# A change to a kernel

A Trainium2 kernel in Tile. Each change is traced through the code before it is run; then its result is given, and at the end why.

## The reference

~~~python
import math
import jax, jax.numpy as jnp
from jax import lax
import numpy as np
D_MODEL = 1024
BATCH = 1
SEQ = 2048
DEPTH = 1
GRID_W = 64
MIX_WIDTH = 2 * D_MODEL
HG_WIDTH = MIX_WIDTH // 2
HG_HEAD_DIM = 128
HG_HEADS = HG_WIDTH // HG_HEAD_DIM
HG_CHUNK = 32
NA_WIDTH = MIX_WIDTH - HG_WIDTH
NA_HEAD_DIM = 64
NA_HEADS = NA_WIDTH // NA_HEAD_DIM
NA_ROWS_MAX = 8
NA_KC = 16
NA_SPAN = 2 * NA_KC
IN_COLS = 5 * HG_WIDTH + 4 * NA_WIDTH
ADA_COLS = 3 * D_MODEL
DEEPNORM_ALPHA = (2 * DEPTH) ** 0.25
DEEPNORM_BETA = (8 * DEPTH) ** -0.25
LN_EPS = 1e-5
RMS_EPS = 1e-6
kernel_name = "hymba_hgrn2_natten_deepnorm_encoder"
def _layernorm(x):
    xf = x.astype(jnp.float32)
    mu = jnp.mean(xf, axis=-1, keepdims=True)
    var = jnp.mean(jnp.square(xf - mu), axis=-1, keepdims=True)
    return (xf - mu) * lax.rsqrt(var + LN_EPS)
def _rmsnorm(x, g):
    xf = x.astype(jnp.float32)
    return xf * lax.rsqrt(jnp.mean(jnp.square(xf), axis=-1, keepdims=True) + RMS_EPS) * g.astype(jnp.float32)
def _hgrn2_lower_bounds(lb_logits):
    p = jax.nn.softmax(lb_logits.astype(jnp.float32), axis=0)
    cs = jnp.cumsum(p, axis=0)
    return cs - cs[0:1]
def _hgrn2_chunk_scan(q, k, v, log_f):
    B, H, S, DK = q.shape
    DV = v.shape[-1]
    C = HG_CHUNK
    N = S // C
    q, k, log_f = (t.reshape(B, H, N, C, DK) for t in (q, k, log_f))
    v = v.reshape(B, H, N, C, DV)
    b = jnp.cumsum(log_f, axis=3)
    b_mid = b[:, :, :, C // 2 - 1:C // 2]
    b_last = b[:, :, :, C - 1:]
    scores = jnp.einsum('bhntd,bhnsd->bhnts', q * jnp.exp(b - b_mid), k * jnp.exp(b_mid - b))
    lower_tri = jnp.tril(jnp.ones((C, C), dtype=bool))
    scores = jnp.where(lower_tri, scores, 0.0)
    o_intra = jnp.einsum('bhnts,bhnsv->bhntv', scores, v)
    q_inter = q * jnp.exp(b)
    k_end = k * jnp.exp(b_last - b)
    decay = jnp.exp(b_last[:, :, :, 0])
    def step(state, xs):
        qc, kc, vc, dc = xs
        o = jnp.einsum('bhtd,bhdv->bhtv', qc, state)
        state = dc[..., None] * state + jnp.einsum('bhtd,bhtv->bhdv', kc, vc)
        return state, o
    xs = tuple(jnp.moveaxis(t, 2, 0) for t in (q_inter, k_end, v, decay))
    _, o_inter = lax.scan(step, jnp.zeros((B, H, DK, DV), q.dtype), xs)
    o = o_intra + jnp.moveaxis(o_inter, 0, 2)
    return o.reshape(B, H, S, DV)
def _hgrn2_branch(q_in, i_in, zf_fw, zf_bw, g_in, lb_fw, lb_bw, norm_g):
    B, S, _ = q_in.shape
    def heads(t):
        return t.astype(jnp.float32).reshape(B, S, HG_HEADS, HG_HEAD_DIM).transpose(0, 2, 1, 3)
    q = heads(q_in)
    v = heads(i_in)
    def direction(z, lb, flip):
        f = heads(lb + (1.0 - lb) * jax.nn.sigmoid(z.astype(jnp.float32)))
        qq, vv = q, v
        if flip:
            f, qq, vv = (jnp.flip(t, axis=2) for t in (f, q, v))
        o = _hgrn2_chunk_scan(qq, 1.0 - f, vv, jnp.log(f))
        return jnp.flip(o, axis=2) if flip else o
    o = direction(zf_fw, lb_fw, False) + direction(zf_bw, lb_bw, True)
    o = _rmsnorm(o.transpose(0, 2, 1, 3), norm_g).reshape(B, S, HG_WIDTH)
    return o.astype(g_in.dtype) * jax.nn.silu(g_in)
def _neighbourhood_attention(q, k, v, rpb):
    B, H, R, W, dh = q.shape
    KR = min(NA_ROWS_MAX, R)
    nqb = W // NA_KC
    qc = jnp.arange(W)
    cs = jnp.clip(qc - NA_KC // 2, 0, W - NA_KC)
    ks = jnp.minimum(cs[::NA_KC], W - NA_SPAN)
    key_cols = ks[:, None] + jnp.arange(NA_SPAN)
    qcols = qc.reshape(nqb, NA_KC)
    cs_b = cs.reshape(nqb, NA_KC)
    kc3 = key_cols[:, None, :]
    col_mask = (kc3 >= cs_b[:, :, None]) & (kc3 < cs_b[:, :, None] + NA_KC)
    col_off = jnp.clip(kc3 - qcols[:, :, None] + NA_KC - 1, 0, 2 * NA_KC - 2)
    col_bias = rpb.astype(jnp.float32)[:, :, col_off]
    scale = NA_HEAD_DIM ** -0.5
    def one_row(r):
        rs = jnp.clip(r - KR // 2, 0, R - KR)
        k_rows = lax.dynamic_slice_in_dim(k, rs, KR, axis=2)
        v_rows = lax.dynamic_slice_in_dim(v, rs, KR, axis=2)
        k_blk = jnp.take(k_rows, key_cols, axis=3)
        v_blk = jnp.take(v_rows, key_cols, axis=3)
        q_row = lax.dynamic_index_in_dim(q, r, axis=2, keepdims=False).reshape(B, H, nqb, NA_KC, dh)
        s = jnp.einsum('bhjqd,bhrjcd->bhjqrc', q_row, k_blk).astype(jnp.float32) * scale
        row_off = rs + jnp.arange(KR) - r + NA_ROWS_MAX - 1
        bias = jnp.take(col_bias, row_off, axis=1).transpose(0, 2, 3, 1, 4)
        s = jnp.where(col_mask[:, :, None, :], s + bias[None], -jnp.inf)
        p = jax.nn.softmax(s.reshape(B, H, nqb, NA_KC, KR * NA_SPAN), axis=-1)
        p = p.reshape(B, H, nqb, NA_KC, KR, NA_SPAN).astype(v.dtype)
        o = jnp.einsum('bhjqrc,bhrjcd->bhjqd', p, v_blk)
        return o.reshape(B, H, W, dh)
    return lax.map(one_row, jnp.arange(R))
def setup_inputs(seed: int = 0) -> dict:
    key = jax.random.key(seed)
    ks = jax.random.split(key, 12)
    f32 = jnp.float32
    x = jax.random.normal(ks[0], (BATCH, SEQ, D_MODEL), f32)
    c = jax.random.normal(ks[1], (BATCH, D_MODEL), f32)
    ada_w = jax.random.normal(ks[2], (DEPTH, D_MODEL, ADA_COLS), f32) * D_MODEL ** -0.5
    ada_b = jax.random.normal(ks[3], (DEPTH, ADA_COLS), f32) * 0.02
    w_in = jax.random.normal(ks[4], (DEPTH, D_MODEL, IN_COLS), f32) * D_MODEL ** -0.5
    lb_logits = jax.random.normal(ks[5], (2, DEPTH, HG_WIDTH), f32)
    hg_norm_g = 1.0 + 0.02 * jax.random.normal(ks[6], (DEPTH, HG_HEAD_DIM), f32)
    rpb = jax.random.normal(ks[7], (DEPTH, NA_HEADS, 2 * NA_ROWS_MAX - 1, 2 * NA_KC - 1), f32) * 0.1
    w_out = jax.random.normal(ks[8], (DEPTH, MIX_WIDTH, D_MODEL), f32) * (MIX_WIDTH ** -0.5 * DEEPNORM_BETA)
    ln_g = 1.0 + 0.02 * jax.random.normal(ks[9], (DEPTH, D_MODEL), f32)
    ln_b = 0.02 * jax.random.normal(ks[10], (DEPTH, D_MODEL), f32)
    return {"x": x, "c": c, "ada_w": ada_w, "ada_b": ada_b, "w_in": w_in, "lb_logits": lb_logits,
            "hg_norm_g": hg_norm_g, "rpb": rpb, "w_out": w_out, "ln_g": ln_g, "ln_b": ln_b}
def reference(x, c, ada_w, ada_b, w_in, lb_logits, hg_norm_g, rpb, w_out, ln_g, ln_b):
    B, S, D = x.shape
    R = S // GRID_W
    lb_fw_all = _hgrn2_lower_bounds(lb_logits[0])
    lb_bw_all = _hgrn2_lower_bounds(lb_logits[1])
    c_act = jax.nn.silu(c)
    split_pts = np.cumsum([HG_WIDTH] * 5 + [NA_WIDTH] * 3).tolist()
    def na_heads(t):
        return t.reshape(B, R, GRID_W, NA_HEADS, NA_HEAD_DIM).transpose(0, 3, 1, 2, 4)
    for l in range(DEPTH):
        mod = c_act @ ada_w[l] + ada_b[l]
        shift, scale, gate = jnp.split(mod, 3, axis=-1)
        h = (_layernorm(x) * (1.0 + scale[:, None, :]) + shift[:, None, :]).astype(x.dtype)
        proj = h @ w_in[l]
        q_h, i_h, zf_fw, zf_bw, g_h, q_n, k_n, v_n, g_n = jnp.split(proj, split_pts, axis=-1)
        y_hg = _hgrn2_branch(q_h, i_h, zf_fw, zf_bw, g_h, lb_fw_all[l], lb_bw_all[l], hg_norm_g[l])
        o_na = _neighbourhood_attention(na_heads(q_n), na_heads(k_n), na_heads(v_n), rpb[l])
        o_na = o_na.transpose(1, 0, 3, 2, 4).reshape(B, S, NA_WIDTH)
        y_na = o_na * jax.nn.silu(g_n)
        y = jnp.concatenate([y_hg, y_na], axis=-1) @ w_out[l]
        z = DEEPNORM_ALPHA * x + gate[:, None, :] * y
        x = (_layernorm(z) * ln_g[l] + ln_b[l]).astype(x.dtype)
    return x
_drawn_inputs = setup_inputs
def setup_inputs(seed=0):
    import zlib
    import numpy as np
    out = dict(_drawn_inputs(seed))
    spreads = {}
    factors = {'ada_b': 4.584, 'hg_norm_g': 68.912, 'rpb': 62.222, 'ln_g': 22.032, 'ln_b': 23.242}
    for name, (base, spread) in spreads.items():
        noise = np.random.default_rng([zlib.crc32(name.encode()), seed]).standard_normal(out[name].shape)
        drawn = base * np.exp(spread * noise) if base else spread * noise
        out[name] = __import__('jax').numpy.asarray(drawn.astype(out[name].dtype))
    for name, factor in factors.items():
        out[name] = (out[name] * factor).astype(out[name].dtype)
    return out
~~~

## The kernel

This version passes the check below. Parts that the changes do not touch are left out, as marked.

~~~python
import math
from contextlib import ExitStack, contextmanager
from itertools import chain
import concourse.bass as bass
import concourse.tile as tile
from concourse import mybir
from concourse.masks import make_identity
from concourse._compat import with_exitstack
F32 = mybir.dt.float32
F32R = mybir.dt.float32r
U32 = mybir.dt.uint32
AF = mybir.ActivationFunctionType
ALU = mybir.AluOpType
PSUM = bass.MemoryType.PSUM
D = 1024
SEQ = 2048
P = 128
KT = D // P
HALF = 1024
GRP = 512
NHEAD = 8
NPAIR = 8
GW = 64
# ... lines 24 to 27 left out
PRI = 1500
RMS_EPS = 1e-6
KS = (0, 8, 24, 32)
WR = 4
AHEAD = 10
@with_exitstack
def body(ctx: ExitStack, tc: tile.TileContext, t):
    nc = tc.nc
    dve, act, pool, pe = nc.vector, nc.scalar, nc.gpsimd, nc.tensor
    dma = nc.sync.dma_start
# ... lines 38 to 41 left out
    hp = main.enter_context(tc.tile_pool(name="hp", bufs=1))
    wp = main.enter_context(tc.tile_pool(name="wp", bufs=2))
# ... lines 44 to 46 left out
    def psum_phase(name, psb, pmap={}):
        with tc.tile_pool(name="p" + name, bufs=1, space=PSUM, reuse_waits="tile") as q:
# ... lines 49 to 51 left out
    def phase(name, bufs, smap={}):
        with tc.tile_pool(name=name, bufs=1, reuse_waits="tile") as p:
            cur.update(pool=p, bufs=bufs, smap=smap)
            yield
    def dram(name, shape, dt=F32):
        if name in t:
            return t[name]
        return nc.dram_tensor(name, shape, dt, kind="Internal").ap()
    yq = [dram(f"yq{i}", (16, P, 512)) for i in range(4)]
    part_d = dram("part_d", (12, P, 512))
    gate_d = dram("gate_d", (8, P))
    c_d = dram("c_d", (D,))
    hs = [dram(f"hs{k}", (P, 2, HALF)) for k in range(KT)]
# ... lines 65 to 72 stand in the diff
    tedge = dram("tedge", (NPAIR, 3, 16, 15, 2, 32))
    tint = dram("tint", (NPAIR, 3, 16, 22, 2, 32))
    cnt = [0]
    def nm(s):
        cnt[0] += 1
        return f"{s}_{cnt[0]}"
    def tl(tag, dt=F32, shape=None):
        if tag in cur["smap"]:
            tag = cur["smap"][tag]
            return sh.tile([P, 512], dt, tag=tag, name=nm(tag), bufs=SH[tag])
        return cur["pool"].tile([P, 512] if shape is None else shape, dt, tag=tag, name=nm(tag), bufs=cur["bufs"].get(tag, 1))
    def y_store(i, tok, yv, dma=dma):
# ... lines 85 to 88 left out
    def ps(tag="mx"):
        if tag == "pj":
            return pp.tile([P, 512], F32, tag=tag, name=nm("pj"))
        tag = cur["map"].get(tag, tag)
        return cur["psum"].tile([P, 512], F32, tag=tag, name=nm("ps"), bufs=cur["ps"][tag])
# ... lines 94 to 107 left out
    mod = {}
# ... lines 109 to 114 left out
        act.activation(r, c8, AF.Exp, scale=-1.0)
# ... lines 116 to 133 left out
    def gate_load(m):
        if m == 0:
            mod["h"] = [short(), short()]
            for i in range(2):
                dma(mod["h"][i], c_d[i * 512:(i + 1) * 512].rearrange("(o n) -> o n", o=1).to_broadcast([P, 512]))
        mod[m] = [tl("x"), tl("x")]
        for i in range(2):
            dma(mod[m][i], t["ada_g"][m][:, i * 512:(i + 1) * 512])
    def gate_sum(m):
        at = adab[:, 16 + m:17 + m]
        for i, dst in enumerate((gsum[:, m:m + 1], gatec[:, m:m + 1])):
            w = mod[m][i]
            pinned(dve.tensor_tensor_reduce(w, w, mod["h"][i], scale=1.0, scalar=at, op0=ALU.mult, op1=ALU.add, accum_out=dst))
            at = dst
        if m == KT - 1:
            dma(gate_d.rearrange("m p -> p m"), gatec)
# ... lines 150 to 155 left out
        act.activation(dst, l, AF.Exp, scale=-0.5)
# ... lines 157 to 161 left out
        xs = []
# ... lines 163 to 169 left out
    def x_stat(mv, xs, i, pin=lambda x: x):
        st = cp.tile([P, 2, 6], F32, tag="bnst", name=nm("bnst"), bufs=4)
        for a in range(2):
            pin(dve.bn_stats(st[:, a, :], xs[i][a]))
        dve.bn_aggr(mv[:, i, :], st)
    def x_rates(mv):
        r = cp.tile([P, 4], F32, tag="xr", name=nm("xr"), bufs=2)
        rstd_of(r, mv[:, :, 1])
        b = cp.tile([P, 4], F32, tag="xb", name=nm("xb"), bufs=2)
        dve.scalar_tensor_tensor(b, mv[:, :, 0], -1.0, r, op0=ALU.mult, op1=ALU.mult)
        return mv, r, b
    def x_mv():
        return cp.tile([P, 4, 2], F32, tag="xmv", name=nm("xmv"), bufs=2)
    def x_stats(xs, pin=lambda x: x):
        mv = x_mv()
        for i in range(4):
            x_stat(mv, xs, i, pin)
        return x_rates(mv)
    def x_scale(xs, how, a, on_act=2, rows=range(4), pin=lambda x: x):
# ... lines 189 to 199 left out
    def h_high(pt, k, hi, early=False):
        tmp = short()
        act.activation(tmp, pt, AF.Identity, scale=scale1[:, k:k + 1], bias=shift[:, k:k + 1])
# ... lines 203 to 209 left out
        dve.tensor_tensor(lo, tmp, hi, op=ALU.subtract)
    hts = {}
# ... lines 212 to 217 left out
        his, los = [], []
        with tc.high_priority(offset=pri):
            for i in range(nb):
                raw = raws() if raws else wp.tile([P, 512], F32, tag="wraw", name=nm("wr"), bufs=WR)
# ... lines 222 to 225 left out
                    hi = wp.tile([P, 512], F32R, tag="whi", name=nm("wh"), bufs=4)
                    lo = wp.tile([P, 512], F32R, tag="wlo", name=nm("wl"), bufs=4)
# ... lines 228 to 232 left out
    def proj_mm(pz, his, los, g, k):
        wh = his[k // 4][:, (k % 4) * P:(k % 4 + 1) * P]
        wl = los[k // 4][:, (k % 4) * P:(k % 4 + 1) * P]
        for n, (a, b) in enumerate(((wh, hts[g, k, 0]), (wh, hts[g, k, 1]), (wl, hts[g, k, 0]))):
            pe.matmul(pz, a, b, start=(k == 0 and n == 0), stop=(k == KT - 1 and n == 2))
    def vproj(src, dst, half, feed=None, fine=False):
        his, los = feed.take(4) if feed else load_split(lambda i: src[:, i * 512:(i + 1) * 512], 4)
        for t2 in range(2):
            pzs = [ps("pj"), ps("pj")]
# ... lines 242 to 269 left out
        pinned(dve.tensor_tensor(lbt, lg, lg, op=ALU.subtract))
# ... lines 271 to 291 left out
        act.activation(e, e, AF.Exp, scale=-1.0)
    def rms_out(u, g, o_sb, sg, tok, rest=False):
# ... lines 294 to 306 left out
        act.activation(r, pss, AF.Ln, scale=1.0 / 128.0, bias=eps_rms)
        act.activation(r, r, AF.Exp, scale=-0.5)
        dve.tensor_mul(r, r, o_sb)
        yv = tl("t")
        dve.tensor_tensor(yv, r, sg, op=ALU.mult)
# ... lines 312 to 314 left out
    HCOL = (("f", 2048), ("b", 3072), ("q", 0), ("i", 1024), ("g", 4096))
    KUS = 0.68
    def hgrn_dense(u, half, bygroup=False, reload=None, feed=None):
        st = {"e": {}, "q": {}, "v": {}, "sg": {}}
# ... lines 319 to 344 left out
        for gs in ((0,), (1,)) if bygroup else ((0, 1),):
# ... lines 346 to 349 left out
                    pz = ps("pj")
# ... lines 351 to 362 left out
    HTOT = 2 * len(HCOL) * KT * KUS
# ... lines 364 to 415 left out
            pu = ps("pu")
# ... lines 417 to 495 left out
            po = ps("po")
# ... lines 497 to 551 left out
        for _ in tail:
# ... lines 553 to 555 left out
    def hgrn_tail(u, half, sgs, ubs, decs, qibs, os_, decb_all):
        R = None
# ... lines 558 to 563 left out
        for g in (1, 0):
            po = os_[g]
            pend = []
            for b in range(3, -1, -1):
# ... lines 568 to 577 left out
                R = rn
# ... lines 579 to 624 left out
        for hh in range(2):
# ... lines 626 to 643 left out
    def bias_pair(p):
        src = nb_d[p * 15:(p + 1) * 15].rearrange("r (q m) -> r q m", m=64)
        pinned(dma(tint[p].rearrange("j q r h k -> r (j q) (h k)")[7:15], src[3:11]))
        pinned(dma(tedge[p].rearrange("j q r h k -> r (j q) (h k)"), src))
    JT = (0, 1, 1, 2)
    def table_ap(tab, nrow, jt, nq, row0, n):
        base = tab[jt, 0, row0, 0, 0:1]
        return bass.AP(tab.tensor, base.offset, [[64, nq], [nrow * 64, 16], [1, n * 64]])
    def load_bias(p, j, kind, pin=lambda x: x):
        bt = tl("bias", shape=[P, cur["bias"], 2, 32])
        bf = bt.rearrange("p a h k -> p (a h k)")
        jt = JT[j]
# ... lines 656 to 663 stand in the diff
            nc.gpsimd.dma_start(bf[0:64, 4 * 64:12 * 64], table_ap(tedge[p], 15, jt, 4, 0, 8))
            nc.gpsimd.dma_start(bf[64:128, 0:12 * 64], table_ap(tint[p], 22, jt, 4, 4, 12))
        return bt
    pbuf, pb_i = [], [0]
# ... lines 668 to 683 left out
        with tc.high_priority(offset=PRI):
# ... lines 685 to 687 left out
    NCOL = (("q", 5120), ("k", 6144), ("g", 8192))
    NCOL0 = (("k", 6144), ("q", 5120), ("g", 8192))
    def evac(pt):
        raw = tl("raw")
        with tc.high_priority(offset=PRI):
            act.activation(raw, pt, AF.Copy)
        return raw
    class Feed:
        def __init__(self, cts):
            self.cts, self.raws, self.tiles = cts, [], []
        def load(self, n):
            while len(self.raws) < min(n, len(self.cts)):
                wv = t["w_in"][self.cts[len(self.raws)]]
                with tc.high_priority(offset=PRI):
                    self.raws.append([])
                    for i in range(2):
                        raw = wp.tile([P, 512], F32, tag="wraw", name=nm("wr"), bufs=WR)
                        dma(raw, wv[:, i * 512:(i + 1) * 512])
                        self.raws[-1].append(raw)
        def split(self, n):
            self.load(n)
            while len(self.tiles) < min(n, len(self.cts)):
                self.tiles.append(([], []))
                for raw in self.raws[len(self.tiles) - 1]:
                    hi = wp.tile([P, 512], F32R, tag="whi", name=nm("wh"), bufs=4)
                    lo = wp.tile([P, 512], F32R, tag="wlo", name=nm("wl"), bufs=4)
                    tc.keep_in_program_order(act.activation(hi, raw, AF.Copy))
                    dve.tensor_tensor(lo, raw, hi, op=ALU.subtract)
                    for x, y in zip(self.tiles[-1], (hi, lo)):
                        x.append(y)
    class Chunks:
        def __init__(self, srcs):
            self.srcs, self.raws, self.tiles, self.taken, self.due = srcs, [], [], 0, []
        def load(self, n):
            while len(self.raws) < min(n, len(self.srcs)):
                with tc.high_priority(offset=PRI):
                    raw = wp.tile([P, 512], F32, tag="wraw", name=nm("wr"), bufs=WR)
                    dma(raw, self.srcs[len(self.raws)])
                    self.raws.append(raw)
        def split(self, ahead=WR):
            n = len(self.tiles)
            if n == len(self.srcs):
                return
            raw = self.raws[n]
            hi = wp.tile([P, 512], F32R, tag="whi", name=nm("wh"), bufs=4)
            lo = wp.tile([P, 512], F32R, tag="wlo", name=nm("wl"), bufs=4)
            pinned(act.activation(hi, raw, AF.Copy))
            dve.tensor_tensor(lo, raw, hi, op=ALU.subtract)
            self.tiles.append((hi, lo))
            self.load(n + 1 + ahead)
        def free(self, lag=2):
            self.due.append(lag)
        def tick(self):
            self.due = [n - 1 for n in self.due]
            while self.due and self.due[0] <= 0:
                self.due.pop(0)
                self.split()
        def take(self, n):
            self.taken += n
            return Part(self, self.taken - n, 0), Part(self, self.taken - n, 1)
    class Part:
        def __init__(self, feed, at, s):
            self.feed, self.at, self.s = feed, at, s
        def __getitem__(self, i):
# ... lines 752 to 787 stand in the diff
            for gs in ((0,), (1,)) if bygroup else ((0, 1),):
                for n, c in NCOL:
                    if feed:
                        i = feed.at
                        feed.at += 1
                        feed.split(i + 1)
                        feed.load(i + 2)
                        his, los = feed.tiles[i]
                    else:
                        wv = t["w_in"][(c + p * P) // P]
                        his, los = early.pop() if early else load_split(lambda i: wv[:, i * 512:(i + 1) * 512], 2)
                    for g in gs:
                        pz = ps("pj")
# ... lines 801 to 808 left out
    NLEN = 2 * len(NCOL) * KT * KUS
    VLEN = 8 * 2.9
# ... lines 811 to 814 left out
    TILE = ((0, 11), (4, 15), (12, 15), (20, 12))
# ... lines 816 to 818 left out
    KC, KW = (0, 8, 24, 40), (24, 32, 32, 24)
# ... lines 820 to 824 left out
              [(1, 3, 2), (2, 3, 2), (0, 3, 2), (3, 3, 2)], [(0, 2, 1), (3, 2, 1), (0, 2, 2), (3, 2, 2)]])
    keysets = []
    class Prep:
# ... lines 828 to 840 stand in the diff
            return self.bk[n] if R == 1 else self.raws[n][R - 2]
        def q(self, R):
            raw = self.src("q", R)
            rv = raw.rearrange("p (r j c) -> p j r c", j=4, c=16)[:, :, ::-1, :]
            a, b = tl("Q", F32R), tl("Q", F32R)
            av, bv = (z.rearrange("p (j r c) -> p j r c", j=4, c=16) for z in (a, b))
            keep = pinned if raw is self.bk.get("q") or self.keep else lambda x: x
# ... lines 848 to 852 left out
        def k(self, i):
            a, b, src, off = KPIECE[self.half][i]
            n = (b - a) * GW
            raw = (self.bk[src] if src in self.bk else self.raws["k"][src])[:, off:off + n]
            o = slice(a * GW, b * GW)
            top, bot = slice(0, 64), slice(64, 128)
            keys = keysets[self.p % len(keysets)]
            keep = pinned if src in self.bk or self.keep else lambda x: x
# ... lines 861 to 867 stand in the diff
            for i, (j, R, e) in enumerate(VROWS[self.half][c]):
                row, n = (TILE[R][0] + e * crows(R, j), crows(R, j))
                n = min(n, TILE[R][0] + TILE[R][1] - row) if j in (0, 3) else n
                src = nv_d[self.p // 2][row * GW + KC[j], self.p % 2 * P:self.p % 2 * P + 1]
                ins = dma(vt[0:n * KW[j], i * P:(i + 1) * P], bass.AP(src.tensor, src.offset, [[GW * 256, n], [256, KW[j]], [1, P]]))
                if self.p == 7 and c in (5, 6):
                    pinned(ins)
                self.V[row, j, n] = vt[0:n * KW[j], i * P:(i + 1) * P]
        def gate(self, R):
            raw = self.src("g", R)
            sg = tl("sg")
            keep = pinned if raw is self.bk.get("g") or self.keep else lambda x: x
            keep(act.activation(sg, raw, AF.Exp, scale=-1.0))
            sigmoid(sg)
            dve.tensor_tensor(sg, raw, sg, op=ALU.mult)
            self.sg[R] = sg
# ... lines 884 to 892 stand in the diff
                self.gate(0)
        def table(self, kind, j):
            key = kind, JT[j]
            if key not in self.bias:
                self.bias[key] = load_bias(self.p, j, kind, pinned if self.first else lambda x: x)
            return self.bias[key]
    class Natten:
        def __init__(self, st):
            self.st, self.p, self.half = st, st.p, st.half
            self.r_base = KBASE[self.half]
            self.po, self.left = {}, {}
            self.order = [(R, j) for R in ((1, 2, 3) if self.half else (0,)) for j in range(4)]
# ... lines 905 to 909 left out
            scs = [ps("sc"), ps("sc")]
# ... lines 911 to 970 left out
                self.po[R] = ps("po")
# ... lines 972 to 992 left out
    def prep_now(st):
        if st.p == 7:
            return {1: [(st.k, 3), (st.gate, 1)], 2: [(st.k, 4), (st.v, 7)], 4: [(st.table, "bot", 0), (st.gate, 2), (st.v, 5)], 5: [(st.q, 3), (st.v, 6)],
                    6: [(st.table, "bot", 1)], 7: [(st.table, "bot", 3)], 8: [(st.gate, 3)]}
        return {0: [(st.k, 3), (st.k, 4)], 1: [(st.q, 3), (st.gate, 2)], 2: [(st.v, 7), (st.v, 5), (st.v, 6)], 4: [(st.gate, 3), (st.table, "bot", 0)],
                6: [(st.table, "bot", 1)], 7: [(st.table, "bot", 3)]}
    def prep_next(st):
        return {0: [(st.fetch, "q")], 1: [(st.fetch, "k0")], 2: [(st.fetch, "k1")], 3: [(st.fetch, "g")], 4: [(st.q, 1)], 5: [(st.k, 0)],
# ... lines 1001 to 1007 stand in the diff
            now, later = prep_now(st), prep_next(nxt) if nxt else {}
        else:
            now, later = {0: [(st.table, "top", 3)]}, first_next(nxt) if nxt else {}
        extra = extra or {}
        for i, (R, j) in enumerate(n.order):
            pipe.append([n, R, j, n.scores(R, j)])
            if st.half and j == 2 and (R < 3 or nxt):
# ... lines 1015 to 1032 left out
    def turn(pipe, n):
        if len(pipe) >= n:
            m, r, j, ss = pipe[-n]
            pipe[-n][3] = m.turned(r, j, ss)
    SH = {"e": 8, "q": 4, "vt": 4, "gt": 2, "sg": 4, "bk": 4}
    HPS = ({"tr": 1, "pu": 1, "pa": 1, "pb": 1, "po": 2}, {"ss": "po", "pc": "po"})
    NPS = {"sc": 2, "pt": 2, "po": 2}
    HB = {"c": 3, "qi0": 1, "qi1": 2, "v": 2, "pm": 1, "ub": 1, "Sf": 5, "Sb": 5, "pd": 1, "dec": 4, "decb": 1, "dsuf": 1, "g": 3, "ei": 1, "de": 2, "ke": 1, "kx": 1, "qx": 1, "x": 4, "t": 2, "cl": 4, "rh": 1, "rl": 1}
# ... lines 1041 to 1048 stand in the diff
        dma(adab, t["ada_b"])
        ws = [([], []) for _ in NCOL0]
        wraw = [[tl("raw"), tl("raw")] for _ in NCOL0]
        feed = Chunks(first_srcs())
# ... lines 1053 to 1055 left out
        def w_split(i, a):
            hi, lo = tl(f"w{i}", F32R), tl("w2l" if i == 2 else f"w{i}", F32R)
# ... lines 1058 to 1062 left out
        xs, mvs, how, pts, tmps = {0: x_load(0)}, {0: x_mv()}, {}, {}, {}
# ... lines 1064 to 1084 left out
        def scale(g, a, n, rows=range(4)):
# ... lines 1086 to 1091 left out
        jobs = {
            (0, 0): [(w_split, 2, 0), (feed.split, 0)],
            (0, 1): [(mod_sum, 2), (feed.split, 0), (scale, 0, 1, 4), (mod_sum, 3)],
            (0, 2): [(mod_sum, 4)],
            (0, 3): [(w_split, 0, 1), (w_split, 1, 1), (w_split, 2, 1), (feed.split, 0)],
            (0, 4): [(mod_sum, 5), (mod_sum, 6)],
# ... lines 1098 to 1104 left out
        xs[1], mvs[1] = x_load(1, (0, 1)), x_mv()
# ... lines 1106 to 1109 left out
        xs[1] += x_load(1, (2, 3))
        acc = {(0, 0): ps("sc"), (1, 0): ps("sc"), (2, 0): ps("po")}
        values = vproj(t["w_v"][0], nv_d[0], 0, feed, True)
        rows = {n: [None, None] for n, _ in NCOL0}
# ... lines 1114 to 1120 stand in the diff
                hi, lo = (w[:, o:o + 512] for o in (a * 512, D + a * 512))
                act.activation(hi, fraw[a], AF.Copy)
                fourth[0].append(hi)
                fourth[1].append(lo)
# ... lines 1125 to 1127 left out
        def fourth_mm(pz, k, low):
            wh, wl = (w[k // 4][:, (k % 4) * P:(k % 4 + 1) * P] for w in fourth)
# ... lines 1130 to 1142 left out
        for n, (g, k) in enumerate(order):
            if (g, k) == (0, 7):
                pz = ps("po")
# ... lines 1146 to 1153 left out
            def ahead():
                if nxt:
                    turn_(*nxt)
                    high(*nxt)
                    low(*nxt)
# ... lines 1159 to 1170 left out
                acc.update({(2, 1): ps("po"), (0, 1): ps("sc"), (1, 1): ps("sc")})
# ... lines 1172 to 1176 left out
            if (g, k) == (0, 7):
# ... lines 1178 to 1183 left out
                first = evac(pz)
                next(values)
            else:
                next(values, None)
            if g:
                feed.tick()
# ... lines 1190 to 1203 stand in the diff
            st.v(c)
# ... lines 1205 to 1213 stand in the diff
            a, b = short(F32R), short(F32R)
            h_piece(xs[g], k, a, b)
# ... lines 1216 to 1247 stand in the diff
                wv = t["w_in"][NCOL[0][1] // P]
                early.append(load_split(lambda i: wv[:, i * 512:(i + 1) * 512], 2))
            yield x
        yield from dense
        yield from vstream(1)
    BTOT = NLEN + 2 * VLEN
# ... lines 1254 to 1259 left out
    def weave(mix, dense, total, steps, last=0, ahead=0.0, rest=False):
        got, done, cum = [], [0.0], 0.0
        def upto(x):
            while done[0] < x and not got:
                try:
                    done[0] += next(dense)
                except StopIteration as e:
                    got.append(e.value)
# ... lines 1268 to 1276 left out
        if last:
            for i, _ in enumerate(tail):
                upto(total * (share + (1 - share) * (i + 1) / last))
        upto(1e5 if rest else 1e9)
        return tail, None if rest else got[0]
    h_alloc()
# ... lines 1283 to 1291 stand in the diff
                hts[g, k, s] = hp.tile([P, GRP], F32R, tag=f"h{g}_{k}_{s}", name=nm("h"))
                dma(hts[g, k, s].bitcast(F32), hs[k][:, s, g * GRP:(g + 1) * GRP])
    with psum_phase("h", *HPS), phase("h", HB, SMH), tc.manual_schedule(engines={mybir.EngineType.PE}):
        hgrn_init()
        tail = iter(())
        for i in range(16):
            half, u = divmod(i, 8)
            if i < 15:
                nxt = hgrn_dense((i + 1) % 8, (i + 1) // 8, i in (6, 7), reload if i == 6 else None)
                tail, st = weave(hgrn(u, half, st, tail), nxt, HTOT, HSUM + (0 if i else 2))
            else:
                early = []
                raws, dense = natten_stream(0, 1, early=early)
# ... lines 1305 to 1324 left out
    def y_raw(tt, q, dma=dma):
        raw = wp.tile([P, 512], F32, tag="wraw", name=nm("yr"), bufs=WR)
# ... lines 1327 to 1329 left out
        raw = y_raw(tt, q)
        hi = wp.tile([P, 512], F32R, tag="whi", name=nm("yh"), bufs=4)
        lo = wp.tile([P, 512], F32R, tag="wlo", name=nm("yl"), bufs=4)
        act.activation(hi, raw, AF.Copy)
        eng.tensor_tensor(lo, raw, hi, op=ALU.subtract)
# ... lines 1335 to 1343 left out
                hi = wp.tile([P, 512], F32R, tag="whi", name=nm("yh"), bufs=4)
                lo = wp.tile([P, 512], F32R, tag="wlo", name=nm("yl"), bufs=4)
# ... lines 1346 to 1349 left out
        kk = slice(i * P, (i + 1) * P)
        yh, yl = yhl
        wh, wl = wo[q * 4 + i, n]
# ... lines 1353 to 1355 left out
    def part_mm(tt, bank="pj"):
        pz = ps(bank)
# ... lines 1358 to 1379 left out
        raw = tl(tag)
# ... lines 1381 to 1386 left out
        hi, lo = w2.get((name, i)) or w2_tiles(name, i, tag)
        act.activation(hi, w2raw[name, i], AF.Copy)
        dve.tensor_tensor(lo, w2raw[name, i], hi, op=ALU.subtract)
# ... lines 1390 to 1402 left out
        def __init__(self, a, b, cst):
            self.tt, self.part, self.cst = (a, b), a < 12, cst
            self.raw, self.hl, self.xt, self.st, self.mv, self.ran = {}, {}, {}, {}, {}, set()
        def fetch(self, name):
            for m, a, q in self.RAWS.get(name, ()):
                self.raw[m] = wp.tile([P, 512], F32, tag="wraw", name=nm("yr"), bufs=WR)
# ... lines 1409 to 1413 left out
                dve.tensor_tensor(r["S1"][:, SR], r["21"][:, SR], r["22a"][:, SR], op=ALU.add)
# ... lines 1415 to 1421 left out
            hi = wp.tile([P, 512], F32R, tag="whi", name=nm("yh"), bufs=4)
            lo = wp.tile([P, 512], F32R, tag="wlo", name=nm("yl"), bufs=4)
# ... lines 1424 to 1427 left out
            self.X, self.Y, self.Z, self.V = ps("X"), ps("Y"), ps("Z"), ps("V")
# ... lines 1429 to 1434 left out
        def three(self, bank, hl, kk, w, start=False, stop=False):
# ... lines 1436 to 1523 left out
    NE = 7
# ... lines 1525 to 1528 left out
        st = st0
# ... lines 1530 to 1532 left out
        for _ in range(4):
# ... lines 1534 to 1536 left out
        for _ in range(2):
# ... lines 1538 to 1724 left out
~~~

## The check

Each version is built for the chip and then run in the instruction-level simulator with its race detector on. The run must end, and the outputs must be finite and agree with the reference within bounds. A version can fail by a data race, a semaphore race, a deadlock, NaN or inf, wrong values, a read of memory that it has not written, or a refusal by the build. The simulator fills memory that was never written with NaN and refuses most reads of bytes that still belong to an earlier tile. Tile gives a tile its slot at its first write; tiles of one tag take their slots in the order in which the code first writes them, while other ready work may be reordered; a deadlock over slots is found when the kernel is built.

## Change 1, to the kernel above

~~~diff
--- before.py
+++ after.py
@@ -65,8 +65,8 @@
     op_d = [dram(f"op{i}", (P, HALF)) for i in range(NHEAD)]
     qb_d = [dram(f"qb{i}", (P, 2, HALF)) for i in range(NHEAD)]
     sg_d = [dram(f"sgd{i}", (P, HALF)) for i in range(NHEAD)]
-    nq_d = [dram(f"nq{i}", (P, 512)) for i in range(NPAIR)]
-    nk_d = [dram(f"nk{i}", (P, 768)) for i in range(NPAIR)]
+    nq_d = [dram(f"nq{i}", (P, HALF)) for i in range(NPAIR)]
+    nk_d = [dram(f"nk{i}", (P, HALF)) for i in range(NPAIR)]
     nv_d = [dram(f"nv{i}", (SEQ, 256)) for i in range(4)]
     ng_d = [dram(f"ng{i}", (P, 512)) for i in range(NPAIR)]
     nb_d = dram("nb_d", (120, 3072))
@@ -656,8 +656,8 @@
         if kind == "mid":
             pin(nc.gpsimd.dma_start(bf, table_ap(tint[p], 22, jt, 8, 0, 15)))
         elif kind == "top":
-            dma(bf[0:64, 0:11 * 64], table_ap(tint[p], 22, jt, 4, 4, 11))
-            dma(bf[64:128, 0:8 * 64], table_ap(tedge[p], 15, jt, 4, 4, 8))
+            nc.gpsimd.dma_start(bf[0:64, 0:11 * 64], table_ap(tint[p], 22, jt, 4, 4, 11))
+            nc.gpsimd.dma_start(bf[64:128, 0:8 * 64], table_ap(tedge[p], 15, jt, 4, 4, 8))
             pool.memset(bf[64:128, 8 * 64:11 * 64], BIG)
         else:
             pool.memset(bf[0:64, 0:4 * 64], BIG)
@@ -752,36 +752,39 @@
             return self.feed.tiles[self.at + i][self.s]
     def first_srcs():
         r = [t["w_v"][0][:, i * 512:(i + 1) * 512] for i in range(4)]
-        for u in range(1, 8):
-            if u % 2 == 0:
-                r += [t["w_v"][u // 2][:, i * 512:(i + 1) * 512] for i in range(4)]
-            r += [t["w_in"][c // P + u][:, i * 512:(i + 1) * 512] for _, c in NCOL0 for i in range(2)]
+        r += [t["w_in"][NCOL0[2][1] // P + 1][:, i * 512:(i + 1) * 512] for i in range(2)]
+        return r + [t["w_v"][1][:, i * 512:(i + 1) * 512] for i in range(4)]
+    SECOND = (2, "v2", 3, 4, 5, "v3", 6, 7)
+    def second_srcs():
+        r = []
+        for x in SECOND:
+            if x in ("v2", "v3"):
+                r += [t["w_v"][int(x[1])][:, i * 512:(i + 1) * 512] for i in range(4)]
+            else:
+                r += [t["w_in"][NCOL0[2][1] // P + x][:, i * 512:(i + 1) * 512] for i in range(2)]
         return r + [t["w_in"][c // P][:, i * 512:(i + 1) * 512] for _, c in HCOL for i in range(2)]
-    def first_stream(st, feed):
-        if st.p % 2 == 0:
-            for _ in vproj(t["w_v"][st.p // 2], nv_d[st.p // 2], 0, feed):
+    def gate_stream(st, feed, gs):
+        his, los = feed.take(2)
+        for g in gs:
+            pz = ps("pj")
+            for k in range(KT):
+                proj_mm(pz, his, los, g, k)
+                if k == KT - 1:
+                    st.raws["g"][g] = evac(pz)
+                    st.piece("g", g)
+                if g == 1 and k % 4 == 3:
+                    feed.free()
                 feed.tick()
-                yield 2.9
-        todo = []
-        for n, c in NCOL0:
-            his, los = feed.take(2)
-            for g in range(2):
-                if st.raws[n][g]:
-                    todo = [(n, g)]
-                    continue
-                pz = ps("pj")
-                for k in range(KT):
-                    proj_mm(pz, his, los, g, k)
-                    if k == KT - 1:
-                        st.raws[n][g] = evac(pz)
-                        todo = [(n, g)]
-                    if g == 1 and k % 4 == 3:
-                        feed.free()
+                yield KUS
+    def second_stream(preps, feed):
+        for x in SECOND:
+            if x in ("v2", "v3"):
+                for _ in vproj(t["w_v"][int(x[1])], nv_d[int(x[1])], 0, feed):
                     feed.tick()
-                    if k == 1 and todo:
-                        st.piece(*todo.pop())
-                    yield KUS
-        st.piece(*todo.pop())
+                    yield 2.9
+            else:
+                yield from gate_stream(preps[x], feed, (0, 1))
+        return (yield from hgrn_dense(0, 0, feed=feed))
     def natten_stream(p, half, feed=None, bygroup=False, early=None):
         raws = {n: [None, None] for n, _ in NCOL}
         def gen():
@@ -828,13 +831,18 @@
         def __init__(self, p, half, raws):
             self.p, self.half, self.raws = p, half, raws
             self.first = half and p == 0
-            self.keep = half and p in (0, 7)
+            self.keep = p in (0, 7) if half else p > 0
             self.Q, self.V, self.sg, self.bias, self.bk = {}, {}, {}, {}, {}
         def fetch(self, name):
-            store, n0, n1 = {"q": (nq_d, 0, 512), "g": (ng_d, 0, 512), "k0": (nk_d, 0, 512), "k1": (nk_d, 512, 768)}[name]
+            store, n0, n1 = {"q": (nq_d, 512, 1024), "g": (ng_d, 0, 512), "k0": (nk_d, 256, 768), "k1": (nk_d, 768, 1024)}[name]
             raw = tl("bk")
             dma(raw[:, 0:n1 - n0], store[self.p][:, n0:n1])
             self.bk[name] = raw
+        def fetch_top(self):
+            for n, g, store, n0, n1 in (("k", 0, nk_d, 0, 512), ("q", 0, nq_d, 0, 512), ("k", 1, nk_d, 512, 768)):
+                raw = tl("bk")
+                dma(raw[:, 0:n1 - n0], store[self.p][:, n0:n1])
+                self.raws[n][g] = raw
         def src(self, n, R):
             if self.half == 0:
                 return self.raws[n][0]
@@ -861,7 +869,7 @@
             for z, x, y in (("KA", top, bot), ("KB", bot, top)):
                 z = keys[z]
                 keep(act.activation(z[x, o], raw[x], AF.Copy))
-                (pinned if self.first and i < 3 else lambda x: x)((nc.gpsimd.dma_start if self.half else dma)(z[y, o].bitcast(F32), z[x, o].bitcast(F32)))
+                (pinned if self.first and i < 3 else lambda x: x)(nc.gpsimd.dma_start(z[y, o].bitcast(F32), z[x, o].bitcast(F32)))
                 dve.tensor_tensor(keys["KL"][x, o], raw[x], z[x, o], op=ALU.subtract)
         def v(self, c, tag=None):
             vt = tl(tag or ("V2" if c > 4 else "V"))
@@ -884,9 +892,9 @@
         def piece(self, n, g):
             if n == "k":
                 self.k(g)
-                dma(nk_d[self.p][:, 256:768] if g else nk_d[self.p][:, 0:256], self.raws[n][g] if g else self.raws[n][g][:, 256:512])
+                dma(nk_d[self.p][:, 512:1024] if g else nk_d[self.p][:, 256:512], self.raws[n][g] if g else self.raws[n][g][:, 256:512])
             elif g:
-                dma({"q": nq_d, "g": ng_d}[n][self.p], self.raws[n][g])
+                dma(nq_d[self.p][:, 512:1024] if n == "q" else ng_d[self.p], self.raws[n][g])
             elif n == "q":
                 self.q(0)
             else:
@@ -1001,7 +1009,8 @@
                 6: [(st.v, 0), (st.v, 1), (st.v, 2)], 7: [(st.q, 2)], 8: [(st.k, 1), (st.k, 2), (st.table, "mid", 0)],
                 10: [(st.v, 3), (st.v, 4), (st.table, "mid", 1)], 11: [(st.table, "mid", 3)] + ([(st.gate, 1)] if st.p < 7 else [])}
     def first_next(st):
-        return {0: [(st.v, 0)], 1: [(st.table, "top", 0), (st.v, 1)], 2: [(st.v, 2)], 3: [(st.table, "top", 1)]}
+        return {0: [(st.fetch_top,), (st.v, 0)], 1: [(st.table, "top", 0), (st.v, 1), (st.k, 0)], 2: [(st.v, 2), (st.k, 1), (st.q, 0)],
+                3: [(st.table, "top", 1)]}
     def natten_woven(st, nxt, pipe, extra=None, finish=False):
         n = Natten(st)
         if st.half:
@@ -1041,8 +1050,10 @@
     SB_ = {"ada": 4, "x": 16, "nb": 1}
     NB0 = {"V": 6, "pbuf": 4, "pt": 4, "yv": 1, "bias": 3, "x": 8, "s": 3}
     NB1 = {"V": 6, "pbuf": 4, "pt": 4, "bias": 3, "Q": 6}
+    SA_ = {"pu": 5, "s": 2}
+    SMA = {"raw": "e", "c": "q", "whole": "sg", "x": "sg", "part": "q", "vo": "vt", "T": "gt", "wr": "bk"}
     SMS = {"raw": "e", "s": "sg", "w0": "bk", "w1": "q", "w2": "vt", "w2l": "gt", "vo": "vt"}
-    SM0 = {"raw": "e", "Q": "q", "sg": "sg", "e": "e", "q": "q", "vo": "vt", "gt": "gt"}
+    SM0 = {"bk": "bk", "raw": "e", "Q": "q", "sg": "sg", "e": "e", "q": "q", "vo": "vt", "gt": "gt"}
     SMH = {"V0": "gt", "e": "e", "q": "q", "vo": "vt", "gt": "gt", "sg": "sg", "raw": "e", "bk": "bk"}
     SM1 = {"raw": "e", "sg": "sg", "vo": "vt", "yv": "vt", "bk": "bk", "V2": "q", "wr": "vt", "wr2": "gt", "wr3": "bk"}
     def startup():
@@ -1114,7 +1125,7 @@
         order = [(g, k) for g in range(2) for k in range(KT)]
         fourth, fraw = ([], []), [tl("raw"), tl("raw")]
         for a in range(2):
-            dma(fraw[a], t["w_in"][NCOL0[0][1] // P + 1][:, a * 512:(a + 1) * 512])
+            dma(fraw[a], t["w_in"][NCOL0[2][1] // P + 1][:, a * 512:(a + 1) * 512])
         def fourth_split():
             w = tl("ada", F32R, [P, 2 * D])
             for a in range(2):
@@ -1190,14 +1201,131 @@
         for _ in values:
             pass
         return rows, feed, first
-    def first_half(raws, feed, first):
-        st = Prep(0, 0, raws)
-        with tc.issue_after(mod["hi"].ins):
-            for n, g in (("k", 0), ("q", 0), ("q", 1), ("g", 1)):
-                st.piece(n, g)
-        with tc.issue_after(mod["vo"].ins):
-            st.piece("k", 1)
-            st.piece("g", 0)
+    AB = {"11": (0, 0), "12": (0, 4), "21": (1, 0), "22": (1, 4)}
+    def block_of(name, k, s):
+        if name in AB:
+            g, k0 = AB[name]
+            return hts[g, k0 + k, s]
+        return sums[name, k, s]
+    sums = {}
+    def sum_piece(k):
+        whole = {}
+        for name in ("21", "22", "11", "12"):
+            a = tl("whole")
+            pool.tensor_tensor(a, block_of(name, k, 0), block_of(name, k, 1), op=ALU.add)
+            whole[name] = a
+        for name, x, y, op in (("S1", "21", "22", ALU.add), ("S2", "S1", "11", ALU.subtract), ("S3", "11", "21", ALU.subtract), ("S4", "12", "S2", ALU.subtract)):
+            w = tl("part")
+            dve.tensor_tensor(w, whole[x], whole[y], op=op)
+            whole[name] = w
+            hi, lo = (tl(f"{name}_{k}_{s}", F32R) for s in range(2))
+            act.activation(hi, w, AF.Copy)
+            dve.tensor_tensor(lo, w, hi, op=ALU.subtract)
+            sums[name, k, 0], sums[name, k, 1] = hi, lo
+    class Pair:
+        ORDER = (("11", "B11"), ("S2", "T2"), ("12", "B21"), ("S3", "T3"), ("S1", "T1"), ("22", "T4"), ("S4", "B22"))
+        def __init__(self, cols, out):
+            self.cols, self.out = cols, out
+            self.raw, self.w = {}, {}
+        def load(self, odd):
+            with tc.high_priority(offset=PRI):
+                for n in ("B11", "B12", "B22", "B21"):
+                    ct, h = self.cols[n[2] == "2"], n[1] == "2"
+                    raw = tl("wr") if odd else wp.tile([P, 512], F32, tag="wraw", name=nm("wr"), bufs=WR)
+                    dma(raw, t["w_in"][ct][:, h * 512:(h + 1) * 512])
+                    self.raw[n] = raw
+        def combine(self, n):
+            r = self.raw
+            if n in ("T1", "T2"):
+                r[n] = tl("T")
+                x, y = {"T1": ("B12", "B11"), "T2": ("B22", "T1")}[n]
+                pool.tensor_tensor(r[n], r[x], r[y], op=ALU.subtract)
+            elif n == "T3":
+                pool.tensor_tensor(r["B12"], r["B22"], r["B12"], op=ALU.subtract)
+                r[n] = r["B12"]
+            else:
+                pool.tensor_tensor(r["T2"], r["B21"], r["T2"], op=ALU.subtract)
+                r[n] = r["T2"]
+        def prepare(self, j):
+            n = self.ORDER[j][1]
+            for m in {0: ("T1", "T2"), 2: ("T3",), 4: ("T4",)}.get(j, ()):
+                self.combine(m)
+            hi = wp.tile([P, 512], F32R, tag="whi", name=nm("wh"), bufs=4)
+            lo = wp.tile([P, 512], F32R, tag="wlo", name=nm("wl"), bufs=4)
+            act.activation(hi, self.raw[n], AF.Copy)
+            dve.tensor_tensor(lo, self.raw[n], hi, op=ALU.subtract)
+            self.w[j] = hi, lo
+        def product(self, j):
+            if j in (0, 4):
+                self.X = ps("sc")
+            if j in (1, 5):
+                self.Y = ps("po")
+            bank = self.Y if j in (1, 3, 5) else self.X
+            wh, wl = self.w.pop(j)
+            name = self.ORDER[j][0]
+            for k in range(4):
+                kk = slice(k * P, (k + 1) * P)
+                hh, hl = (block_of(name, k, s) for s in range(2))
+                for n, (a, b) in enumerate(((wh, hh), (wh, hl), (wl, hh))):
+                    pe.matmul(bank, a[:, kk], b, start=(j in (0, 1, 4, 5) and k == 0 and n == 0), stop=(k == 3 and n == 2), skip_group_check=True)
+            with tc.high_priority(offset=PRI):
+                if j == 0:
+                    self.p1 = tl("pu")
+                    act.activation(self.p1, bank, AF.Copy)
+                elif j in (1, 3):
+                    u = tl("pu")
+                    dve.tensor_tensor(u, bank, self.p1, op=ALU.add)
+                    self.u2, self.u3 = (u, None) if j == 1 else (self.u2, u)
+                else:
+                    c = tl("c")
+                    if j == 2:
+                        act.activation(c, bank, AF.Copy)
+                    else:
+                        dve.tensor_tensor(c, bank, self.u2 if j == 6 else self.u3, op=ALU.add)
+                    i, g = {2: (0, 0), 4: (1, 1), 5: (0, 1), 6: (1, 0)}[j]
+                    dma(self.out[i][:, g * GRP:(g + 1) * GRP], c)
+    def dense_half(preps, feed, first, second):
+        def ahead():
+            preps[1].raws["g"][0] = first
+            yield from gate_stream(preps[1], feed, (1,))
+            for _ in vproj(t["w_v"][1], nv_d[1], 0, feed):
+                feed.tick()
+                yield
+        col = dict(NCOL0)
+        pairs = [Pair((col["k"] // P + u, col["q"] // P + u), (nk_d[u], nq_d[u])) for u in range(1, 8)]
+        for i, _ in enumerate(ahead()):
+            if i in (0, 4, 8, 10):
+                sum_piece((0, 4, 8, 10).index(i))
+            if i == 8:
+                pairs[0].load(0)
+        pairs[1].load(1)
+        jobs = [(pr, j) for pr in pairs for j in range(7)]
+        AHD = 2
+        for n in range(AHD):
+            jobs[n][0].prepare(jobs[n][1])
+        for n, (pr, j) in enumerate(jobs):
+            if n + AHD < len(jobs):
+                jobs[n + AHD][0].prepare(jobs[n + AHD][1])
+            pr.product(j)
+            if j == 3 and n // 7 + 2 < len(pairs):
+                pairs[n // 7 + 2].load(n // 7 % 2)
+            if n == len(jobs) - 5:
+                second.load(WR)
+            if n >= len(jobs) - 2:
+                second.split(0)
+            if n % 4 == 3 and 2 <= n // 4 + 1 < 8:
+                bias_pair(n // 4 + 1)
+            if 8 <= n < 40 and n % 4 == 0:
+                gate_load(n // 4 - 2)
+            if 8 <= n < 40 and n % 4 == 3:
+                gate_sum(n // 4 - 2)
+    def first_half(preps, feed):
+        st = preps[0]
+        for n, g in (("k", 0), ("k", 1), ("q", 0), ("g", 0), ("q", 1), ("g", 1)):
+            st.piece(n, g)
+        preps[1].piece("g", 0)
+        for _ in range(WR - 2):
+            feed.split(0)
         for j in (0, 1):
             st.table("top", j)
         for c in range(3):
@@ -1205,9 +1333,14 @@
         pipe, xs = [], {}
         def rows(g):
             xs[g] = x_load(2 + g)
-        how = {}
-        def stats(g):
-            how[g] = x_stats(xs[g], pinned)
+        how, mvs = {}, {}
+        def stats(g, i):
+            if i == 0:
+                mvs[g] = x_mv()
+            for j in (i, i + 1):
+                x_stat(mvs[g], xs[g], j, pinned)
+            if i:
+                how[g] = x_rates(mvs[g])
         def scale(g, a):
             x_scale(xs[g], how[g], a, pin=pinned)
         def piece(g, k):
@@ -1216,32 +1349,36 @@
             dma(hs[k][:, 0, g * GRP:(g + 1) * GRP], a.bitcast(F32))
             dma(hs[k][:, 1, g * GRP:(g + 1) * GRP], b.bitcast(F32))
         slots = {i: [] for i in range(32)}
-        slots[0].append((bias_pair, 1))
-        for m in range(8):
-            slots[2 + m].append((gate_load, m))
-            slots[4 + m].append((gate_sum, m))
-        slots[5].append((lower_bounds,))
-        for g, i in ((0, 11), (1, 22)):
+        slots[1].append((lower_bounds,))
+        for g, i in ((0, 3), (1, 16)):
             slots[i].append((rows, g))
-            slots[i + 1].append((stats, g))
-            slots[i + 2 - g].append((scale, g, 0))
-            slots[i + 5 - g].append((scale, g, 1))
+            slots[i + 1].append((stats, g, 0))
+            slots[i + 2].append((stats, g, 2))
+            slots[i + 3].append((scale, g, 0))
+            slots[i + 6].append((scale, g, 1))
             for k in range(KT):
-                slots[i + 3 - g + k].append((piece, g, k))
-        for u in range(2, 8):
-            slots[4 * u - 6].append((bias_pair, u))
+                slots[i + 4 + k].append((piece, g, k))
+        got, done = [], [0.0]
+        dense = second_stream(preps, feed)
+        def upto(x):
+            while done[0] < x and not got:
+                try:
+                    done[0] += next(dense)
+                except StopIteration as e:
+                    got.append(e.value)
+        total, first = 6 * 2 * KT * KUS + 2 * VLEN + HTOT, 16.0
+        feed.load(WR + 4)
+        upto(first)
+        cum = 0
         for w in range(8):
             extra = {i: slots[4 * w + i] for i in range(4)}
-            if w < 7:
-                nxt = Prep(w + 1, 0, {n: [None, None] for n, _ in NCOL})
-                if w == 0:
-                    nxt.raws["k"][0] = first
-                dense, total, steps = first_stream(nxt, feed), NLEN + (0 if w % 2 == 0 else VLEN) - (0 if w else KT * KUS), 8
-            else:
-                nxt, dense, total, steps = None, hgrn_dense(0, 0, feed=feed), HTOT, 10
-            r = weave(natten_woven(st, nxt, pipe, extra, w == 7), dense, total, steps, ahead=0 if w else AHEAD * KUS)[1]
+            nxt = preps[w + 1] if w < 7 else None
+            for c in natten_woven(st, nxt, pipe, extra, w == 7):
+                cum += c
+                upto(first + (total - first) * cum / 66)
             st = nxt
-        return r
+        upto(1e9)
+        return got[0]
     def border_dense(dense, early):
         for i, x in enumerate(vstream(0)):
             if i == 6:
@@ -1283,9 +1420,13 @@
     with psum_phase("n0", NPS), tc.manual_schedule(engines={mybir.EngineType.PE}):
         with phase("st", SB_, SMS), tc.manual_schedule(engines={getattr(mybir.EngineType, e) for e in ("PE", "SP", "Activation", "DVE")}):
             raws, feed, first = startup()
+        with phase("sa", SA_, SMA):
+            preps = [Prep(u, 0, raws if u == 0 else {n: [None, None] for n, _ in NCOL}) for u in range(8)]
+            second = Chunks(second_srcs())
+            dense_half(preps, feed, first, second)
         with phase("n0", NB0, SM0):
             natten_init(4, 0)
-            st = first_half(raws, feed, first)
+            st = first_half(preps, second)
     def reload(g):
         for k in range(KT):
             for s in range(2):
~~~

### Trace

1. The hunks, in order:
 - `nq_d`, `nk_d` widen to (P, 1024).
 - `load_bias` "top" DMAs and the key DMA in `k` move to the GpSimd queue.
 - `first_srcs` shrinks to 10 chunks; `second_srcs`, `gate_stream`, `second_stream` replace `first_stream`.
 - `Prep`: `keep`, the `fetch` ranges, new `fetch_top`, and the `piece` store ranges change.
 - `first_next` gains `fetch_top`, `k`, `q` calls.
 - New maps `SA_`, `SMA`; `SM0` gains "bk".
 - `startup`: `fraw` loads a gate weight tile instead of a key one.
 - New `sum_piece`, `Pair`, `dense_half`; `first_half` rewritten with new slots; a new phase "sa".

2. Store ranges. `piece("k", 0)` writes columns 256:512 and `piece("k", 1)` writes 512:1024. Half 1 reads `k0` at 256:768 and `k1` at 768:1024. The old store was offset by 256, so these are the same tokens. `q` group 1 goes to 512:1024 and is fetched there. For pairs 1 to 7, `Pair.product` writes both groups of both tensors. These ranges agree.

3. Algebra of `Pair`, with A split by token group and K half, and B by K half and column tile. T1 = B12 - B11, T2 = B22 - T1, T3 = B22 - B12, T4 = B21 - T2. S1 = A21 + A22, S2 = S1 - A11, S3 = A11 - A21, S4 = A12 - S2.
 - j=0: X = A11·B11, kept as `p1`. j=1: Y = S2·T2, u2 = Y + p1.
 - j=2: X gains A12·B21, which is C11, stored at `(0, 0)`.
 - j=3: Y gains S3·T3, u3 = Y + p1.
 - j=4: new X = S1·T1, plus u3 is C22, stored at `(1, 1)`.
 - j=5: new Y = A22·T4, plus u3 is C21 (the sign of T4 is reversed, so addition is right), stored at `(0, 1)`.
 - j=6: X gains S4·B22, plus u2 is C12, stored at `(1, 0)`.
 All four are the Winograd results. Does the in-place T3 destroy a B12 still needed? T1 has read it at j=0; no later use exists.

4. PSUM accumulation. Starts fall at j in (0, 1, 4, 5) with k == 0 and n == 0. X and Y are separate tiles ("sc", "po"), so one group's start does not clear the other's bits; by the Trainium skill's PSUM page a start clears its whole 2 KiB bank on the written quadrants. The mid-group reads of X after j=0 and of Y after j=1 are allowed there when synchronised, and Tile orders them. Closed.

5. New operands for legality: `pool.tensor_tensor` takes SBUF tiles only (`whole`, T1, raws). The PSUM operands go to `act.activation` and to `dve.tensor_tensor` with one PSUM input each. The PSUM page permits both.

6. Slots of "wraw". `pairs[i+2].load` is emitted at j == 3, while the old B22 is read only by `prepare(6)`, emitted at j == 4. Can that close a cycle? The load's DMA waits for that read; the read waits for a `whi` slot freed by earlier matmuls, none of which wait for the new load. SP is not in a manual order in "sa". No cycle shows. At n = 44 `second.load(WR)` follows the last pair's four loads; splits at n = 47 and 48 plus two in `first_half` give 4 tiles from 4 raws. Counts match.

7. Slots of `e` (8): six startup rows, `first`, and one evacuation for pair 1, group 1, make eight. "bk" (4) serves three `fetch_top` tiles per pair. `T` (2) serves T1 and T2. These fit. The "sa" pool holds 32 sum tiles of 2 KiB, 5 "pu" and 2 "s": 78 KiB. "st" holds at least 32 + 32 + 12 = 76 KiB by its visible tags. The total cannot be formed.

8. Pace of gates and values. The first 16.0 of dense work covers gate 2 (10.88) and two steps of `v2`. Gate 3 group 0 appears near 39.5, gate 4 near 50.4, gate 5 near 61.3, gate 6 near 95, gate 7 near 106. With about 18.2 per window before the last, each is emitted before its pair's window. `nv_d[2]` ends near 34 and is read for pair 4 in window 3; `nv_d[3]` ends near 90 and is read for pair 6 in window 5. Closed.

9. Removed slot work against its replacement. `gate_load(n // 4 - 2)` at n = 8, 12, …, 36 gives 0 to 7; `gate_sum` at n = 11, …, 39 gives 0 to 7. `lower_bounds` stays in slot 1. All eight gate parts remain.

10. The bias tables. The old code had `slots[0].append((bias_pair, 1))` and `for u in range(2, 8): slots[4 * u - 6].append((bias_pair, u))`. Both are removed. The new call is `if n % 4 == 3 and 2 <= n // 4 + 1 < 8: bias_pair(n // 4 + 1)`. By hand: n = 3 gives 1, rejected by `2 <=`; n = 7 gives 2; n = 15 gives 4; n = 27 gives 7; n = 31 gives 8, rejected. Who then runs `bias_pair(1)`? No printed line does. `startup` has left-out lines, but they are unchanged, and the old code needed its own call for pair 1 in slot 0 after `startup`, so pair 0 is what that phase covers.

11. Consumer of pair 1. In window 0, `first_next(preps[1])` has `(st.table, "top", 0)`, which calls `load_bias(1, 0, "top")`. It reads `table_ap(tint[p], 22, jt, 4, 4, 11)`, rows 4 to 14 of `tint[1]`, and `table_ap(tedge[p], 15, jt, 4, 4, 8)`, rows 4 to 11 of `tedge[1]`. `bias_pair` is the printed writer of `tint` rows 7 to 14 and of all of `tedge`. Both are Internal DRAM tensors, so rows 7 to 14 of `tint[1]` and rows 4 to 11 of `tedge[1]` were never written. Could another writer exist under these names? A fill of the outer `tint` rows may stand in left-out lines, but not the bias values of pair 1. The read is on every schedule.

12. Remaining places: the key copies on the GpSimd queue are plain F32 copies between SBUF partitions, ordered by Tile. `KPIECE[0][1]` is left out, so whether 256 columns of the `k` group-1 tile suffice rests on it; the visible need is 11 key rows, 704 columns, inside 768.

13. Forecast. The fault in steps 10 and 11 is certain and arrives in window 0 of the first half: the tables of pair 1 are loaded from DRAM that nothing has written. The simulator holds NaN there, so the scores of heads 2 and 3 would be spoiled if the run went on. The unwritten read comes first; NaN in the output is its consequence and the second candidate.

Verdict before the run: it reads memory that it has not written, or goes out of bounds (chance of passing: 5 in 100).

### Result

The version produced NaN or inf.

~~~text
NonfiniteError: tint has 32768 nan elements, 72.72727272727273%
~~~

## Trying a fix

Steps 10 and 11 found it: the "top" read of `tint[1]` covers 4·16·11·64 = 45056 elements; rows 7 to 14 hold 4·16·8·64 = 32768, exactly 8/11 or 72.727%. The repair must supply `bias_pair(1)`; the loop's lower bound is where it was lost.

~~~diff
--- before.py
+++ after.py
@@ -1314,5 +1314,5 @@
             if n >= len(jobs) - 2:
                 second.split(0)
-            if n % 4 == 3 and 2 <= n // 4 + 1 < 8:
+            if n % 4 == 3 and 1 <= n // 4 + 1 < 8:
                 bias_pair(n // 4 + 1)
             if 8 <= n < 40 and n % 4 == 0:
~~~

At n = 3 the call now runs for pair 1, and n = 7 to 27 still serve pairs 2 to 7. Both tables of pair 1 are thus written before the first window reads them. The two added DMAs run between DRAM tensors and take no tile slot; `nb_d` is likely filled during startup. The remaining risk is a fault the NaN hid, in the space of phase "sa", the gate tiles or the new slot orders. Chance of passing: 82 in 100.

The patched version passed the check.

The run confirms that pair 1's missing `bias_pair` was the fault; the patched version was not run on a chip. The patch cures it, adds no order beyond the missing writes, and gives up no part of the change. The old place, `slots[0]` in `first_half`, was not tried here. The forecast's "`nb_d` is likely filled during startup" rests on left-out lines. No hunk was tested alone.

## Why change 1 failed

The deciding rule comes from the code and the message: the bytes that are read from an Internal DRAM tensor need a writer before that read. Before the change, `slots[0].append((bias_pair, 1))` supplied that writer for pair 1 ahead of its "top" loads. The fault would be there on a chip too, which would add whatever bytes lay there as bias (not run).

The trace in hindsight. Steps 10 and 11 decided it, by running the condition at n = 3 and finding pair 1's reader.

Step 6 is false: "the old B22 is read only by `prepare(6)`"; T2 and T3 also read it, in `prepare(0)` and `prepare(2)`. `prepare(6)` is the last reader.

Step 9 is false in one clause, "`lower_bounds` stays in slot 1": the change moves it there from slot 5.

Step 13 and the verdict ranked the outcomes wrongly: the check reported NaN, the second candidate, and found it in `tint`, not in an output.

Step 11 is false twice: "rows 4 to 14" of `tint[1]` is rows 4 to 17, and "rows 4 to 11" of `tedge[1]` is rows 4 to 14, because the four windows step by one row.

The count settles step 11's doubt about a fill: the three other rows of each window were finite. Steps 7 and 12 left a space total and `KPIECE` open, on left-out lines; the patched version, which differs from the failing one in one bound, passed.

To carry over. When per-index calls move from a list of slots into a strided loop with a range test, list the indices the new test admits and compare them with the old calls, first index included. Then find the first reader of each index that is missing.
